# Output stores of the log-softmax tile loop issued one tile later from the scalar queue, with the loop's prologue, trip mapping and tail rearranged

A Trainium2 kernel in Tile, reviewed for correctness before it was run.

## The reference

~~~python
import numpy as np
def setup_inputs():
    batch, seq, vocab = 16, 512, 50000
    return {
        "x": np.random.randn(batch, seq, vocab).astype(np.float32),
    }
def reference(x: np.ndarray) -> np.ndarray:
    max_x = np.max(x, axis=-1, keepdims=True)
    shifted = x - max_x
    log_sum_exp = np.log(np.sum(np.exp(shifted), axis=-1, keepdims=True))
    return (shifted - log_sum_exp).astype(np.float32)
import numpy as _np_drawn
_drawn = setup_inputs
def setup_inputs():
    _np_drawn.random.seed(99010983)
    return _drawn()
~~~

## The kernel before

This version passed the check below.

~~~python
from contextlib import ExitStack
import concourse.bass as bass
import concourse.tile as tile
from concourse import bass_utils, mybir
from concourse._compat import with_exitstack
FP32 = mybir.dt.float32
ACT = mybir.ActivationFunctionType
ALU = mybir.AluOpType
AX = mybir.AxisListType.X
P = 128
SQ = 32
G = 4
R = P // G
C = 3125
NBUF = 4
NS = 4
GS = G * NS
RS = P // GS
class Count:
    def __init__(self, sem):
        self.sem = sem
        self.seen = 0
    def next(self, ins, n=1):
        self.seen += n
        return ins.wait_op(self.sem, self.seen, "sem-ge")
    def settle(self, engine):
        if self.seen:
            engine.wait_ge(self.sem, self.seen).then_inc(self.sem, -self.seen)
        self.seen = 0
def take(engine, sem, n=16):
    engine.wait_ge(sem, n).then_inc(sem, -n)
def cols(c):
    return slice(c * C, (c + 1) * C)
@with_exitstack
def kernel_body(
    ctx: ExitStack,
    tc: tile.TileContext,
    x: bass.AP,
    out: bass.AP,
):
    nc = tc.nc
    xf = x.flatten_outer_dims()
    of = out.flatten_outer_dims()
    N, V = xf.shape
    W = V // G
    assert N % R == 0 and W == NS * C and V == GS * C
    ntiles = N // R
    rounds = (ntiles - NBUF) // NBUF
    assert ntiles % NBUF == 0 and rounds >= 2
    tail = range(1 + rounds * NBUF, ntiles - 1)
    xt = xf.rearrange("(t r) (g w) -> t (r g) w", r=R, g=G)
    ot = of.rearrange("(t r) (g w) -> t (r g) w", r=R, g=G)
    xs = xf.rearrange("(t s r) (g w) -> t s (r g) w", s=NS, r=RS, g=GS)
    os = of.rearrange("(t s r) (g w) -> t s (r g) w", s=NS, r=RS, g=GS)
    def run(a, first, n):
        part = a[first : first + NBUF * n].rearrange("(q i) p w -> q i p w", i=NBUF)
        return lambda q, i: part[bass.ds(q, 1), i].rearrange("o p w -> (o p) w")
    data = ctx.enter_context(tc.tile_pool(name="data", bufs=1))
    stats = ctx.enter_context(tc.tile_pool(name="stats", bufs=1))
    consts = ctx.enter_context(tc.tile_pool(name="consts", bufs=1))
    dump_pool = ctx.enter_context(
        tc.tile_pool(name="dump", bufs=1, space=bass.MemoryType.PSUM)
    )
    sum_pool = ctx.enter_context(
        tc.tile_pool(name="sums", bufs=1, space=bass.MemoryType.PSUM)
    )
    ones = {g: consts.tile([P, P], FP32, name=f"ones{g}") for g in (G, GS)}
    bufs = [data.tile([P, W], FP32, name=f"buf{j}") for j in range(NBUF)]
    dump = dump_pool.tile([P, C], FP32, name="dump")
    sums = sum_pool.tile([P, NBUF + NS], FP32, name="sums")
    rowsums = [sums[:, k : k + 1] for k in range(NBUF + NS)]
    def each(n, width, name):
        return [stats.tile([P, width], FP32, name=f"{name}{j}") for j in range(n)]
    negms, parts, scales, scaleds = (
        each(NBUF, NS, n) for n in ("negm", "part", "scale", "scaled")
    )
    negmaxs, logs = each(NBUF + NS, SQ, "negmax"), each(NBUF + NS, 1, "logsum")
    (sub_sum,) = each(1, NS, "sub_sum")
    (negp,) = each(1, 1, "negp")
    (allneg,) = each(1, SQ, "allneg")
    (rowneg,) = each(1, SQ // G, "rowneg")
    (spread,) = each(1, SQ, "spread")
    ctx.enter_context(tc.tile_critical())
    def sem(name):
        return ctx.enter_context(nc.semaphore(name))
    landed = [sem(f"landed{j}") for j in range(NBUF)]
    landed_part = [sem(f"landed_part{s}") for s in range(NS)]
    stored = [sem(f"stored{j}") for j in range(NBUF)]
    ready = sem("ones_ready")
    on_dve = Count(sem("on_dve"))
    on_act = Count(sem("on_act"))
    shifted = Count(sem("shifted"))
    agreed = Count(sem("agreed"))
    rescaled = Count(sem("rescaled"))
    summed = Count(sem("summed"))
    summed_part = Count(sem("summed_part"))
    added = Count(sem("added"))
    logged = Count(sem("logged"))
    subtracted = Count(sem("subtracted"))
    block = ctx.enter_context(nc.Block())
    @block.gpsimd
    def _(gpsimd):
        k = 0
        for g in (GS, G):
            view = ones[g].rearrange("p (r g) -> p r g", g=g)
            r = P // g
            gpsimd.memset(ones[g], 1.0).then_inc(ready)
            gpsimd.affine_select(
                out=view, in_=view, pattern=[[-g, r], [0, g]], base=0,
                channel_multiplier=1, compare_op=ALU.is_ge, fill=0.0,
            ).wait_op(ready, k + 1, "sem-ge").then_inc(ready)
            gpsimd.affine_select(
                out=view, in_=view, pattern=[[g, r], [0, g]], base=g - 1,
                channel_multiplier=-1, compare_op=ALU.is_ge, fill=0.0,
            ).wait_op(ready, k + 2, "sem-ge").then_inc(ready)
            k += 3
    @block.sync
    def _(sync):
        def load(j, src):
            sync.dma_start(out=bufs[j], in_=src).then_inc(landed[j], 16)
        def load_parts(j, t):
            for s in range(NS):
                sync.dma_start(out=bufs[j][:, cols(s)], in_=xs[t, s]).then_inc(
                    landed_part[s], 16
                )
        load_parts(0, 0)
        for t in range(1, NBUF):
            load(t, xt[t])
        take(sync, stored[0], 16 * NS)
        load(0, xt[NBUF])
        src = run(xt, NBUF + 1, rounds - 1)
        with sync.Fori(0, rounds - 1) as q:
            for i in range(NBUF):
                j = (i + 1) % NBUF
                take(sync, stored[j])
                load(j, src(q, i))
        for t in tail:
            take(sync, stored[t % NBUF])
            load(t % NBUF, xt[t])
        take(sync, stored[NBUF - 1])
        load_parts(NBUF - 1, ntiles - 1)
        for j in range(NBUF - 1):
            take(sync, stored[j])
        take(sync, stored[NBUF - 1], 16 * NS)
    @block.vector
    def _(vector):
        def share(k, g, op, negate):
            on_dve.next(
                vector.transpose(out=allneg, in_=negp.to_broadcast([P, SQ]))
            ).then_inc(on_dve.sem)
            on_dve.next(
                vector.tensor_reduce(
                    out=rowneg[:, : SQ // g],
                    in_=allneg.rearrange("p (r g) -> p r g", g=g),
                    op=op, axis=AX, negate=negate,
                )
            ).then_inc(on_dve.sem)
            on_dve.next(
                vector.tensor_copy(
                    out=spread.rearrange("p (r g) -> p r g", g=g),
                    in_=rowneg[:, : SQ // g, None].to_broadcast([P, SQ // g, g]),
                )
            ).then_inc(on_dve.sem)
            on_dve.next(
                vector.transpose(out=negmaxs[k], in_=spread)
            ).then_inc(agreed.sem)
        def subtract(k, buf):
            logged.next(
                vector.tensor_scalar(
                    out=buf, in0=buf, scalar1=negmaxs[k][:, 0:1], scalar2=logs[k],
                    op0=ALU.add, op1=ALU.subtract,
                )
            ).then_inc(subtracted.sem)
        def whole(j):
            take(vector, landed[j])
            for c in range(NS):
                vector.tensor_reduce(
                    out=negms[j][:, c : c + 1], in_=bufs[j][:, cols(c)],
                    op=ALU.max, axis=AX, negate=True,
                ).then_inc(shifted.sem if c < NS - 1 else on_dve.sem)
            on_dve.next(vector.nop()).then_inc(shifted.sem)
            vector.tensor_reduce(
                out=negp, in_=negms[j], op=ALU.min, axis=AX
            ).then_inc(on_dve.sem)
            share(j, G, ALU.min, False)
            rescaled.next(
                vector.tensor_mul(out=scaleds[j], in0=scales[j], in1=parts[j])
            ).then_inc(summed.sem)
            subtract(j, bufs[j])
        def in_parts(j):
            for s in range(NS):
                take(vector, landed_part[s])
                vector.reduce_max(
                    out=negp, in_=bufs[j][:, cols(s)], axis=AX
                ).then_inc(on_dve.sem)
                share(NBUF + s, GS, ALU.max, True)
                if s:
                    subtract(NBUF + s - 1, bufs[j][:, cols(s - 1)])
            subtract(NBUF + NS - 1, bufs[j][:, cols(NS - 1)])
        def settle():
            for count in (on_dve, rescaled, logged):
                count.settle(vector)
        in_parts(0)
        settle()
        with vector.Fori(0, rounds):
            for i in range(NBUF):
                whole((i + 1) % NBUF)
            settle()
        for t in tail:
            whole(t % NBUF)
        in_parts(NBUF - 1)
    @block.scalar
    def _(scalar):
        def log(k):
            added.next(
                scalar.activation(out=logs[k], in_=rowsums[k], func=ACT.Ln)
            ).then_inc(logged.sem)
        def store(j, dst, buf):
            subtracted.next(scalar.dma_start(out=dst, in_=buf)).then_inc(stored[j], 16)
        def whole(j, dst):
            for c in range(NS):
                shifted.next(
                    scalar.activation(
                        out=dump, in_=bufs[j][:, cols(c)], func=ACT.Exp,
                        bias=negms[j][:, c : c + 1], scale=1.0,
                        accum_out=parts[j][:, c : c + 1],
                    )
                ).then_inc(on_act.sem)
                on_act.next(scalar.nop())
            agreed.next(
                scalar.activation(
                    out=scales[j], in_=negms[j], func=ACT.Exp,
                    bias=negmaxs[j][:, 0:1], scale=-1.0,
                )
            ).then_inc(rescaled.sem)
            log(j)
            store(j, dst, bufs[j])
        def in_parts(j, t):
            for s in range(NS):
                agreed.next(
                    scalar.activation(
                        out=dump, in_=bufs[j][:, cols(s)], func=ACT.Exp,
                        bias=negmaxs[NBUF + s][:, 0:1], scale=1.0,
                        accum_out=sub_sum[:, s : s + 1],
                    )
                ).then_inc(summed_part.sem)
                if s:
                    store(j, os[t, s - 1], bufs[j][:, cols(s - 1)])
                log(NBUF + s)
            store(j, os[t, NS - 1], bufs[j][:, cols(NS - 1)])
        def settle():
            for count in (on_act, shifted, agreed, added, subtracted):
                count.settle(scalar)
        nc.scalar.preload_act_table_set("natural_log_exp_and_others")
        in_parts(0, 0)
        settle()
        dst = run(ot, 1, rounds)
        with scalar.Fori(0, rounds) as q:
            for i in range(NBUF):
                whole((i + 1) % NBUF, dst(q, i))
            settle()
        for t in tail:
            whole(t % NBUF, ot[t])
        in_parts(NBUF - 1, ntiles - 1)
    @block.tensor
    def _(tensor):
        def whole(j):
            for c in range(NS):
                ins = tensor.matmul(
                    rowsums[j], ones[G], scaleds[j][:, c : c + 1],
                    start=c == 0, stop=c == NS - 1,
                )
                if c == 0:
                    summed.next(ins)
            ins.then_inc(added.sem)
        def in_parts():
            for s in range(NS):
                summed_part.next(
                    tensor.matmul(
                        rowsums[NBUF + s], ones[GS], sub_sum[:, s : s + 1],
                        start=True, stop=True,
                    )
                ).then_inc(added.sem)
            summed_part.settle(tensor)
        tensor.wait_ge(ready, 6)
        in_parts()
        with tensor.Fori(0, rounds):
            for i in range(NBUF):
                whole((i + 1) % NBUF)
            summed.settle(tensor)
        for t in tail:
            whole(t % NBUF)
        in_parts()
_INS = ['x']
_OUTS = [((16, 512, 50000), 'float32')]
def kernel(**inputs):
    import numpy as _np
    import concourse.bacc as _bacc
    import concourse.tile as _tile
    from concourse import mybir as _mybir
    from concourse.bass_utils import run_bass_kernel_spmd as _run
    nc = _bacc.Bacc("TRN2", target_bir_lowering=False, num_devices=1)
    arrays, args = {}, []
    for name in _INS:
        a = _np.ascontiguousarray(inputs[name])
        if a.dtype.kind in "iu":
            a = a.astype(_np.int64)
        arrays[f"in_{name}_dram"] = a
        args.append(nc.dram_tensor(f"in_{name}_dram", a.shape, _mybir.dt.from_np(a.dtype), kind="ExternalInput").ap())
    for i, (shape, dtype) in enumerate(_OUTS):
        dt = _mybir.dt.from_np(_np.dtype(dtype))
        args.append(nc.dram_tensor(f"out_{i}_dram", shape, dt, kind="ExternalOutput").ap())
    with _tile.TileContext(nc) as tc:
        kernel_body(tc, *args)
    r = _run(nc, [arrays], core_ids=[0])
    got = tuple(r.results[0][f"out_{i}_dram"] for i in range(len(_OUTS)))
    return got[0]
~~~

## The change

The scalar queue used to end each tile by waiting for the vector engine's final subtraction so that it could issue that tile's output DMA, which kept the next tile's exponentials waiting. The change issues the store of tile t-1 inside tile t, after two of its four exponentials, when the subtraction should be long finished. Tile 1 is computed before the loop without a store. The loop then computes tiles 2 to 253 while storing 1 to 252, and the tail computes 254 and stores 253 and 254 before the last split tile.

~~~diff
--- before.py
+++ after.py
@@ -13,8 +13,9 @@
 R = P // G
 C = 3125
 NBUF = 4
 NS = 4
+GATE = 2
 GS = G * NS
 RS = P // GS
 class Count:
     def __init__(self, sem):
@@ -216,10 +217,12 @@
                 scalar.activation(out=logs[k], in_=rowsums[k], func=ACT.Ln)
             ).then_inc(logged.sem)
         def store(j, dst, buf):
             subtracted.next(scalar.dma_start(out=dst, in_=buf)).then_inc(stored[j], 16)
-        def whole(j, dst):
+        def whole(j, dst=None):
             for c in range(NS):
+                if c == GATE and dst is not None:
+                    store((j - 1) % NBUF, dst, bufs[(j - 1) % NBUF])
                 shifted.next(
                     scalar.activation(
                         out=dump, in_=bufs[j][:, cols(c)], func=ACT.Exp,
                         bias=negms[j][:, c : c + 1], scale=1.0,
@@ -233,9 +236,8 @@
                     bias=negmaxs[j][:, 0:1], scale=-1.0,
                 )
             ).then_inc(rescaled.sem)
             log(j)
-            store(j, dst, bufs[j])
         def in_parts(j, t):
             for s in range(NS):
                 agreed.next(
                     scalar.activation(
@@ -253,15 +255,18 @@
                 count.settle(scalar)
         nc.scalar.preload_act_table_set("natural_log_exp_and_others")
         in_parts(0, 0)
         settle()
+        whole(1)
+        settle()
         dst = run(ot, 1, rounds)
         with scalar.Fori(0, rounds) as q:
             for i in range(NBUF):
-                whole((i + 1) % NBUF, dst(q, i))
+                whole((i + 2) % NBUF, dst(q, i))
             settle()
-        for t in tail:
-            whole(t % NBUF, ot[t])
+        for t in tail[1:]:
+            whole(t % NBUF, ot[t - 1])
+        store(t % NBUF, ot[t], bufs[t % NBUF])
         in_parts(NBUF - 1, ntiles - 1)
     @block.tensor
     def _(tensor):
         def whole(j):
~~~

## The check

The check is the build for the chip, then a run in the instruction-level simulator with its race detector on. The run must end, and the outputs must be finite and agree with the reference within bounds. The ways it can end:

A. it passes
B. a data race: two accesses to the same memory (SBUF, PSUM or DRAM) that nothing orders, a PSUM bank conflict among them
C. a semaphore race: a wait that different increments can meet, or an increment or clear that is not ordered with a wait and can change what the wait sees
D. deadlock or hang: instructions wait on each other for ever, whether the build finds the cycle, the simulator stops, or the run times out
E. NaN or inf turns up in an output or on the way
F. wrong values: finite, but they differ from the reference by more than the check allows
G. a read of memory that was never written or still holds another tile's data, or an access out of bounds
H. the build refuses the kernel: no space, an operand or instruction that the hardware rules do not allow, or a check of the builder such as low-precision accumulation
I. the chip stops the program with an error

## The review, before the run

Sizes: N = 8192, R = 32, so `ntiles` = 256, `rounds` = 63 and `tail` = range(253, 255). W = 12500 and C = 3125.

**Tile and address mapping.** `whole((i + 2) % NBUF, dst(q, i))` computes tile 2+4q+i, that is 2..253. `dst(q, i)` is tile 1+4q+i, that is 1..252. The buffer stored is `(j - 1) % NBUF` = (i+1)%4, which equals (1+4q+i)%4. `tail[1:]` is the single tile 254: buffer 2 is computed while `ot[253]` is stored from buffer 1. `store(t % NBUF, ot[t], bufs[t % NBUF])` then runs with t = 254, buffer 2. Tiles 0 and 255 still go through `in_parts`. Every output tile is written once.

**`subtracted`, the place of least trust.** The vector engine adds one per `subtract`; only scalar waits and clears.
- `in_parts(0, 0)` sees 4 and settles 4.
- `whole(1)` waits on none, so `seen` is 0, the second `settle` skips this semaphore, and tile 1's increment stays pending.
- Trip 0 waits for 1..4, met by tiles 1..4, and settles -4. Tile 5's increment comes before or after the clear and is left over either way.
- Each later trip therefore starts with `seen` = 0 and one increment owed, as the traced body assumes.
- After the loop the waits are 1 (tile 253), 2 (tile 254) and 3..6 (the parts). The vector engine supplies exactly six.

Tile 5's increment is not ordered with the -4. That is new for this semaphore. `shifted` and `agreed` already had the same pattern: the vector engine could start the next tile's reductions and `share` before scalar settled. One in-order producer feeds one waiter that does its own subtraction, so no wait can be met by a wrong increment.

**Other scalar counts.** The extra `settle` after `whole(1)` returns `on_act` (4), `shifted` (4), `agreed` (1) and `added` (1) to a base of zero. Each trip then consumes 16, 16, 4 and 4. Vector and tensor still settle on tiles 1..4. The offset is harmless because each waiter subtracts only what it has itself waited for.

**Deadlock.** The store of t-1 waits for `subtract(t-1)`, which needs `log(t-1)`, issued earlier on scalar. The vector engine runs that subtraction before tile t's reductions, and scalar has already seen two of those at c == 2. Sync's load of t+4 needs the store of t, which is issued in `whole(t+1)`; tile t+1's load does not depend on it. At the end, load 253 needs store 249, load 254 needs 250, and `load_parts` of 255 needs 251. All three stores are issued in trip 62. The closing takes get 252, 253, 254 and 4×16 from the parts.

**Data buffers.** `bufs[j]`: the subtraction precedes the store through `subtracted`, and the store precedes the reload through `stored[j]`. The exponentials' reads complete before the subtraction because of `on_act.next(scalar.nop())` and then `logged`. Deferring the store only delays the reload.

**Statistics.** `logs[j]` is rewritten by tile t+4. Scalar sees `subtract(t)` done at the store in `whole(t+1)`, three tiles earlier. `negms`, `negmaxs`, `scales` and `parts` are reused only after the `stored`/`landed` chain or after `added`. `negp`, `allneg`, `rowneg` and `spread` are touched only by the unchanged vector code.

**PSUM.** `dump` is 12,500 bytes per partition, seven banks; `sums` takes the eighth. The Trainium skill's PSUM page makes a shared bank and quadrant the hazard between engines. Matmul writes and the Ln read of `sums` remain ordered by `added`, and in the other direction, for the whole tiles, by `logged`, the vector engine and `summed`. In `whole`, successive writes of `dump` are separated by the nops, and the moved store sits between them harmlessly.

**Build and numerics.** It is the same DMA form with one wait; `dst=None` is handled, and `t` is bound after the one-tile loop. The arithmetic and the activation table set are unchanged. No read of unwritten memory is added.

Chances: A 90%, B 2%, C 4%, D 1%, E 0.5%, F 1%, G 0.5%, H 0.5%, I 0.5%.
Forecast: A.

## The result

The version passed the check. It also gave the right result on a Trainium2 chip.

## An earlier try

An earlier version of this change deadlocked:

~~~text
DeadlockException: Deadlock detected!
simulate(): machine quiescent with 44 timeline(s) still parked — deadlock:
  core 0 I-142: parked on SemWait { wait: SyncWait { sync_type: semaphore, id: 109, ant_name: Some("stored1"), wait_mode: sem_ge_imm, wait_value: Some(16), wait_reg: None }, receive_overhead_ns: 0 }
  core 0 I-226: parked on SemWait { wait: SyncWait { sync_type: semaphore, id: 117, ant_name: Some("rescaled"), wait_mode: sem_ge_imm, wait_value: Some(2), wait_reg: None }, receive_overhead_ns: 7 }
  core 0 I-227: parked on DeviceAcquire { device: Engine { engine: DVE, component: WAIT_STAGE }, role: OTHER, parts: DeviceParts { mask: 65535, mode: 0 } }
  core 0 I-228: parked on DeviceAcquire { device: Engine { engine: DVE, component: WAIT_STAGE }, role: OTHER, parts: DeviceParts { mask: 65535, mode: 0 } }
  core 0 I-346: parked on DeviceAcquire { device: Engine { engine: Activation, component: WAIT_STAGE }, role: OTHER, parts: DeviceParts { mask: 65535, mode: 0 } }
  core 0 I-346: parked on SemWait { wait: SyncWait { sync_type: semaphore, id: 115, ant_name: Some("shifted"), wait_mode: sem_ge_imm, wait_value: Some(5), wait_reg: None }, receive_overhead_ns: 8 }
[cut]
~~~

From that version to this one:

~~~diff
--- before.py
+++ after.py
@@ -257,6 +257,7 @@
         in_parts(0, 0)
         settle()
         whole(1)
+        settle()
         dst = run(ot, 1, rounds)
         with scalar.Fori(0, rounds) as q:
             for i in range(NBUF):
~~~

## Which parts matter

Each of these was run through the same check:

- the change without its part at lines 260 to 263 (from `whole((i + 1) % NBUF, dst(q, i))`) of the kernel before: read memory that it had not written, or went out of bounds ("RuntimeError: Attempt to read data for sbuf tensor scale2_88 (id: 22) accessed memory that's uninitialized")

## Why

The deferral moves a store past the tile it belongs to. It therefore holds only if counts, buffers and addresses all move together.

**Base of the counted waits.** The loop body is traced once, so its wait values repeat on every trip. The `settle()` after `whole(1)` takes `on_act` and `shifted` back from 4, and `agreed` and `added` back from 1. The body then waits for 1..16 and 1..4, and its own `settle()` subtracts the same amounts.

The earlier try lacked that one line, and its deadlock decides the point. There `shifted.seen` was 4 on entry, so the body waited for 5..20. Trip 0 passed: tile 1 had left 4, tiles 2 to 5 added 16, and 20 was subtracted. Trip 1 begins with tile 6 and again asks for 5, counting now from zero.

- Scalar order: the first exponential of tile 6 comes before the third, where the store of tile 5 sits, and before the `scales` activation that increments `rescaled`.
- Vector order in `whole`: four increments of `shifted`, then `share`, then `rescaled.next(`. A fifth increment belongs to the next tile, after that wait.

Scalar waits for a fifth increment that lies behind the vector engine's wait. The vector engine waits for an activation that lies behind scalar's wait. The log's `shifted` value 5 and `rescaled` value 2 agree, since tile 6 is second in its vector trip. Sync's wait on `stored1` fits as well: reloading buffer 1 needs tile 5's store. The trip is counted from the code; the log does not print it.

**Buffer index.** Vector still starts its loop at tile 1 with `whole((i + 1) % NBUF)`. Scalar has already done tile 1, so it must use `whole((i + 2) % NBUF, dst(q, i))`. With lines 260 to 263 left as before, scalar's first loop tile uses buffer 1 again while vector is on tile 2. Tile 2's `shifted` and `agreed` increments satisfy the waits, and `scales[1]` is written instead of `scales[2]`. Vector's `tensor_mul` then reads `scales[2]`. The run stopped on exactly that read, of "scale2_88".

**Store against subtraction.** `subtracted` keeps tile 1's increment through the second `settle()`, because `if self.seen:` skips a count of zero. Each trip begins with one increment owed and subtracts the four it waited for. Had that settle taken the increment as well, the store of tile 1 would have waited for tile 2's subtraction, which needs tile 2's later exponentials and `log` from behind that store on the scalar queue: by the code, a deadlock (not run).

**Store against reload.** The store names `bufs[(j - 1) % NBUF]`, and sync reloads only after `take(sync, stored[j])`. Naming `bufs[j]` would have sent out the current tile before its subtraction (not run).

**Tail.** Given `ntiles % NBUF == 0`, `tail` always holds two tiles, so `tail[1:]` is never empty and `t` is bound for the last store.

The evidence does not settle whether other values of `GATE` work, or whether the change is faster. The next tile's increments may arrive before or after a negative clear. The argument that either order works rests on the code.

## On a chip

The chip also gave the right result, but a pass there shows only the interleavings that occurred. For the increments that may fall on either side of a clear, the argument for the rest is in the code: one waiter subtracts only what it has already waited for. For the moved DMA, the Trainium skill's DMA page says only the full 16 means the data has landed, and the code takes the full amount before it reuses a buffer.

## The review in hindsight

The forecast was right. Two steps decided it. One was the tile mapping, which matched scalar's tiles 2..253 with stores 1..252. The other was the sentence that the extra `settle` "returns `on_act` (4), `shifted` (4), `agreed` (1) and `added` (1) to a base of zero". The runs bear out both: without that line the kernel deadlocks, and with lines 260 to 263 (index and tail) left as before it reads an unwritten `scales[2]`.

The one real flaw is weighting. The review named `subtracted` as the place of least trust and recorded the new `settle` as a number that comes out right. It did not work out what happens without it. Tracing the body's first wait on a second trip, 5 against at most 4 increments, would have shown that this single line keeps the loop alive. The review did explain why the remaining leftover, in `subtracted`, is safe: its `seen` is zero when the body is traced. Without the line, `shifted.seen` would have been four.

## What to carry to other kernels

When an iteration is peeled off a loop whose waits carry fixed counts, compute the body's first wait on its second trip as well as its first; a count left over at entry can pass trip 0 and deadlock on trip 1. Distinguish increments that are merely pending from increments already counted by the code that traces the body. When one engine's loop is shifted by a tile, check that its buffer indices, store addresses and tail shift with it, because semaphores count events and will accept the right number from the wrong tile.
